# A change to a kernel

A Trainium2 kernel in raw Bass. Each change is traced through the code before it is run; then its result is given, and at the end why.

## The inputs

From the reference program:

~~~python
D_MODEL = 1024
BATCH = 1
SEQ = 256
DEPTH = 2
GRID_W = 64
CTX_LEN = 256
LN_EPS = 1e-5
D_CONV = 512
CONV_WIDTH = 31
N_Q_HEADS = 8
N_KV_HEADS = 2
HEAD_DIM = 64
WINDOW = 128
BLOCK = 128
ROPE_BASE = 10000.0
D_ATTN = N_Q_HEADS * HEAD_DIM
D_KV = N_KV_HEADS * HEAD_DIM
N_MLSTM_HEADS = 4
MLSTM_HEAD_DIM = 128
D_MLSTM = N_MLSTM_HEADS * MLSTM_HEAD_DIM
CHUNK = 64
N_GATE_COLS = 2 * 2 * N_MLSTM_HEADS
N_BRANCHES = 3
IN_SPLITS = (2 * D_CONV, D_ATTN, D_KV, D_KV, D_MLSTM, D_MLSTM, D_MLSTM, D_MLSTM, N_GATE_COLS, N_BRANCHES * D_MODEL)
D_IN = 2 * D_CONV + D_ATTN + 2 * D_KV + 4 * D_MLSTM + N_GATE_COLS + N_BRANCHES * D_MODEL
N_EXPERTS = 16
N_GROUPS = 4
EXPERTS_PER_GROUP = N_EXPERTS // N_GROUPS
TOP_K = 2
D_EXPERT = 512
kernel_name = "hybrid_conv_swa_mlstm_moe_dit"
_drawn_inputs = setup_inputs
def setup_inputs(seed: int = 0) -> dict:
    key = jax.random.key(seed)
    ks = iter(jax.random.split(key, 40))
    f32 = jnp.float32
    def nrm(shape, scale):
        return jax.random.normal(next(ks), shape, f32) * scale
    D = D_MODEL
    beta = (8.0 * DEPTH) ** -0.25
    f_bias = jnp.linspace(3.0, 6.0, N_MLSTM_HEADS, dtype=f32)
    ig_b = nrm((DEPTH, 2, N_MLSTM_HEADS), 0.1)
    fg_b = f_bias + nrm((DEPTH, 2, N_MLSTM_HEADS), 0.1)
    return {
        "x": nrm((BATCH, SEQ, D), 1.0),
        "c": nrm((BATCH, D), 1.0),
        "ctx": nrm((BATCH, CTX_LEN, D), 1.0),
        "c_ctx": nrm((D,), 1.0),
        "ln_in_g": 1.0 + nrm((D,), 0.02),
        "ln_in_b": nrm((D,), 0.02),
        "w_router": nrm((D, N_EXPERTS), D ** -0.5),
        "b_router": nrm((N_EXPERTS,), 0.01),
        "w_mod": nrm((DEPTH, D, 6 * D), D ** -0.5),
        "b_mod": nrm((DEPTH, 6 * D), 0.02),
        "w_in": nrm((DEPTH, D, D_IN), D ** -0.5),
        "conv_w": nrm((DEPTH, CONV_WIDTH, D_CONV), CONV_WIDTH ** -0.5),
        "conv_b": nrm((DEPTH, D_CONV), 0.02),
        "conv_ln_g": 1.0 + nrm((DEPTH, D_CONV), 0.02),
        "conv_ln_b": nrm((DEPTH, D_CONV), 0.02),
        "w_a_out": nrm((DEPTH, D_CONV, D), D_CONV ** -0.5),
        "attn_sink": nrm((DEPTH, N_Q_HEADS), 0.5),
        "w_b_out": nrm((DEPTH, D_ATTN, D), D_ATTN ** -0.5),
        "mlstm_gate_b": jnp.stack([ig_b, fg_b], axis=2),
        "mlstm_norm_g": 1.0 + nrm((DEPTH, D_MLSTM), 0.02),
        "w_c_out": nrm((DEPTH, D_MLSTM, D), D_MLSTM ** -0.5),
        "w_out": nrm((DEPTH, D, D), beta * D ** -0.5),
        "ln1_g": 1.0 + nrm((DEPTH, D), 0.02),
        "ln1_b": nrm((DEPTH, D), 0.02),
        "moe_w_gu": nrm((DEPTH, N_EXPERTS, D, 2 * D_EXPERT), D ** -0.5),
        "moe_w_dn": nrm((DEPTH, N_EXPERTS, D_EXPERT, D), beta * D_EXPERT ** -0.5),
        "ln2_g": 1.0 + nrm((DEPTH, D), 0.02),
        "ln2_b": nrm((DEPTH, D), 0.02),
    }
def setup_inputs(seed=0):
    import zlib
    import numpy as np
    out = dict(_drawn_inputs(seed))
    spreads = {}
    factors = {'conv_b': 6.042,
     'conv_ln_g': 7.382,
     'conv_ln_b': 8.0,
     'attn_sink': 22.82,
     'mlstm_norm_g': 7.351}
    for name, (base, spread) in spreads.items():
        noise = np.random.default_rng([zlib.crc32(name.encode()), seed]).standard_normal(out[name].shape)
        drawn = base * np.exp(spread * noise) if base else spread * noise
        out[name] = __import__('jax').numpy.asarray(drawn.astype(out[name].dtype))
    for name, factor in factors.items():
        out[name] = (out[name] * factor).astype(out[name].dtype)
    return out
~~~

## The kernel

This version passes the check below. Parts that the changes do not touch are left out, as marked.

~~~python
from contextlib import ExitStack
import numpy as np
import concourse.bass as bass
from concourse import mybir
F32 = mybir.dt.float32
ALU = mybir.AluOpType
ACT = mybir.ActivationFunctionType
AX_X = mybir.AxisListType.X
P = 128
D = 1024
KD = D // P
DEPTH = 2
S_LAT, S_CTX = 256, 256
T = S_LAT + S_CTX
TT = T // P
# ... lines 16 to 21 left out
NE, NG, EPG, DE, TOP_K = 16, 4, 4, 512, 2
# ... lines 23 to 26 left out
K_SCALE = MH ** -0.5
# ... lines 28 to 42 left out
N_MOD = 6 * KD
# ... lines 44 to 64 left out
MOD_AT = 2 * max(len(group) for group in MOD_GROUPS[:SUMMED]) - 2
# ... lines 66 to 78 left out
    return sum(len(halves) for halves in MOD_HALVES[:g + 1])
# ... lines 80 to 89 left out
assert sum(len(halves_at_merge(0, j)) for j in range(KD)) == len(MOD_HALVES[SUMMED])
# ... lines 91 to 108 left out
def spread_copies(layer, kind, i):
    done = []
    for group in range(len(SPREAD_GATES[layer]) // SPREAD_KEPT[layer]):
        last = (SPREAD_KEPT[layer] * (group + 1) - 1, KD - 1)
# ... lines 113 to 168 left out
NORM_TILES = [TT] + [token_tiles(l) for l in range(DEPTH) for which in range(2)]
def norm_tiles(w):
    return sum(NORM_TILES[:w])
def norm_steps(w):
    return sum(tiles if x == 2 * DEPTH - 1 else tiles // 2 for x, tiles in enumerate(NORM_TILES[:w]))
# ... lines 174 to 201 left out
def psum_order():
    order = [("c",), ("prep",)]
    order += [("tr1", 0, h, k) for h in range(2) for k in FIRST_K] + [("modt", 0)]
    for l in range(DEPTH):
# ... lines 206 to 217 left out
        order += [("mv", l, 0, h) for h in range(TT // 2)]
        order += [("mv", l, 1, 0), ("mean_parts", l), ("mv", l, 1, 1), ("mean", l)]
# ... lines 220 to 230 left out
        order += [("cols", l)]
# ... lines 232 to 249 left out
        order += [("scores", l)]
        order += [("nat", l, t, c) for t in range(nt // 2 - 1, nt) for c in range(2)]
        order += [("g2", l, c) for c in range(nt) if l]
# ... lines 253 to 258 stand in the diff
        if b is None:
            b, turn = turn % ROTATED, turn + 1
        place[key] = (b, uses[b])
        uses[b] += 1
# ... lines 263 to 300 left out
def build(nc, a, out):
    order, place = psum_order()
    with ExitStack() as ctx:
        def sb(name, shape):
            return ctx.enter_context(nc.sbuf_tensor(name, shape, F32))
        H = sb("H", [P, TT, D])
# ... lines 307 to 325 left out
        before = consts[:, 1, 2 * S_LAT + 3 * P:2 * S_LAT + 4 * P]
        ident = sb("ident", [P, P])
# ... lines 328 to 343 left out
        eps = sb("eps", [P, 1])
# ... lines 345 to 347 left out
        st = sb("st", [P, TT, 12])
        mv = sb("mv", [P, TT, 2])
        sd = sb("sd", [P, TT])
        rstd = sb("rstd", [P, TT])
# ... lines 352 to 396 left out
        y_tok = [buf.rearrange("p a b -> p (a b)")[:, u * 2 * D:(u + 1) * 2 * D] for buf in (yab[:, :, :], arena[:, :, :])
                 for u in range(2)]
        routing = mqk[:, :, :].rearrange("p a b -> p (a b)")
# ... lines 400 to 410 left out
        r_pick = routing[:, o:o + 2 * TT * NE].rearrange("p (c t e) -> p c t e", c=2, t=TT)
        o += 2 * TT * NE
        r_blocks = routing[:, o:o + 2 * TT].rearrange("p (c t) -> p c t", c=2)
        o += 2 * TT
        r_place = routing[:, o:o + 2 * TT].rearrange("p (c t) -> p c t", c=2)
        assert o + 2 * TT <= 3 * D
        o = 3 * D
        table = routing[:, o:o + 3 * MAX_BLOCKS]
        o += 3 * MAX_BLOCKS
        no_row = routing[:, o:o + MAX_BLOCKS]
        o += MAX_BLOCKS
        x_row_f, y_row_f = routing[:, o:o + MAX_BLOCKS], routing[:, o + MAX_BLOCKS:o + 2 * MAX_BLOCKS]
# ... lines 423 to 436 left out
        g2_last = upad[:, :, :, :].rearrange("p a b c -> p (a b c)")[:, D:2 * D]
# ... lines 438 to 444 left out
        for x in range(2):
            staging[f"values{x}"] = values[:, x * D:(x + 1) * D]
            staging[f"context{x}"] = H[:, 2 + x, :]
        for x in range(3):
            staging[f"told{x}"] = routing[:, x * D:(x + 1) * D]
# ... lines 450 to 452 left out
        staging["bias"] = upad[:, :, :, :].rearrange("p a b c -> p (a b c)")[:, 0:D]
        staging["rows"] = upad[:, :, :, :].rearrange("p a b c -> p (a b c)")[:, D:2 * D]
# ... lines 455 to 457 left out
        ln_g, ln_b = ln_rows[:, 0:D], ln_rows[:, D:2 * D]
        def ln_rows_of(w):
            return (ln_g, ln_b) if w % 2 == 0 else g_rows
        g_rows = [qkT[:, 4:6, :].rearrange("p a b -> p (a b)"),
                  upad[:, :, :, :].rearrange("p a b c -> p (a b c)")[:, 0:D]]
# ... lines 463 to 465 left out
        mod_rows = upad[:, :, :, :].rearrange("p a b c -> p (a b c)")[:, 2 * TT * P:2 * TT * P + 512]
        upad_flat = upad[:, :, :, :].rearrange("p a b c -> p (a b c)")
        probs_buf = [[upad_flat[:, 0:T], upad_flat[:, T:2 * T]], [arena[:, 4, :], arena[:, 7, :]]]
        rden_buf = upad_flat[:, 3 * T:3 * T + 2 * P]
# ... lines 470 to 475 stand in the diff
        sum_bufs = [ln_rows[:, x * 512:(x + 1) * 512] for x in range(SUM_BUFS)]
        sum_rows = [values[:, 0:4 * 512].rearrange("p (k n) -> p k n", k=4), convT[:, :, :]]
        spread_rows = [[qkT[:, 4, :], qkT[:, 5, :], upad_flat[:, 3 * T:4 * T]],
                       [yab[:, 2 * x:2 * x + 2, S_LAT:T] for x in range(3)]]
# ... lines 480 to 485 left out
        def sem(name):
            return ctx.enter_context(nc.semaphore(name))
# ... lines 488 to 503 left out
        h_ready = sem("h_ready")
        ln_var, ln_std = sem("ln_var"), sem("ln_std")
# ... lines 506 to 534 left out
        quad_loaded = [sem(f"quad_tokens_loaded{u}") for u in range(2)]
        us_stored = [sem(f"token_rows_stored{t}") for t in range(TT)]
        route_row_loaded, routed = sem("routing_constants_loaded"), sem("slot_rows_ready")
        y_stored = [sem(f"block_output_stored{u}") for u in range(2)]
# ... lines 539 to 544 stand in the diff
        def wait_ready(eng, *key):
            eng.wait_ge(ready[place[key][0]], place[key][1] + 1)
        def wait_bank(pe, *key):
            if place[key][1] > 0:
                pe.wait_ge(drained[place[key][0]], place[key][1])
        def wait_drained(eng, *key):
            eng.wait_ge(drained[place[key][0]], place[key][1] + 1)
# ... lines 552 to 563 left out
        def drained_of(*key):
            return drained[place[key][0]]
        pairs_done = [0, len(attention_pairs(0))]
        blk_base = [sum(n_blocks[:l]) for l in range(DEPTH)]
        quad_base = [sum(n_quads[:l]) for l in range(DEPTH)]
# ... lines 569 to 578 left out
        def quads_before(l, u):
            return sum((n - 1 + u) // 2 for n in n_quads[:l])
        def stores_before(l, u):
            return sum((n + 1 - u) // 2 for n in n_blocks[:l])
# ... lines 583 to 684 left out
        def _(sp):
            def load(key):
# ... lines 687 to 717 left out
                for dst, src in pairs:
                    sp.dma_start(dst, src).then_inc(loaded[s], 16)
            def load_when_free(key):
                n = index[key]
                if key == ("a", 1, 0):
                    for t in range(2):
                        sp.wait_ge(gathered[t], 16)
                if n >= NS:
                    sp.wait_ge(stream[n - NS][1], stream[n - NS][2])
# ... lines 727 to 731 left out
            def wait_stage_free(l, name):
                if name.startswith("values") and l == 0:
                    sp.wait_ge(summed, len(MOD_HALVES[SUMMED]))
                elif name.startswith("values"):
                    wait_ready(sp, "hv", l, len(UNITS) - 1, token_tiles(l) // 2 - 1)
                elif name.startswith("context"):
                    wait_ready(sp, "tr1", l, 1, KD // 2 - 1)
                elif name == "band":
                    sp.wait_ge(s_ready, pairs_done[l] + len(attention_pairs(l)))
                elif name == "norm_g":
                    wait_head_norm(sp, l, NORMED)
                elif name.startswith("yab"):
                    wait_ready(sp, "yb", l, KD - 1)
                elif name.startswith("uT"):
                    wait_ready(sp, "nat", l, token_tiles(l) - 1, 1)
                elif name.startswith("told"):
                    wait_ready(sp, "table", l)
                elif name == "consts0":
                    wait_ready(sp, "router", l, token_tiles(l) // 2 - 1)
                elif name == "consts1":
                    wait_ready(sp, "count", l)
                elif name in ("gain", "bias"):
                    sp.wait_ge(rows_used, 2 * l + 2)
                elif name == "rows":
                    wait_ready(sp, "scores", l)
                elif l and name in ("arena2", "arena3"):
                    wait_ready(sp, *out_keys(l)[-1])
                else:
                    sp.wait_ge(quads_ready[1], quad_base[l] + 1)
                    for t in range(token_tiles(l)):
                        sp.wait_ge(us_stored[t], 16 * (l + 1))
            def stage(l, n):
# ... lines 764 to 768 left out
                else:
                    sp.wait_ge(w_loaded[(n - stages) % NX], 16 * (NE * l + 2 + (n - stages) // NX))
                sp.dma_start(staging[name], expert_parts(l)[x][e]).then_inc(w_staged[name], 16)
# ... lines 772 to 777 left out
            def load_expert(l):
                parts = expert_parts(l)
                for x in range(NX):
                    n = index[("expert", l, x // 2)]
                    if x % 2 == 0:
                        sp.wait_ge(stream[n - NS][1], stream[n - NS][2])
                    sp.dma_start(ring[:, n % NS, (x % 2) * D:(x % 2 + 1) * D], parts[x][0]).then_inc(w_loaded[x], 16)
                for n in range(STAGES_EARLY[l] + 4, N_STAGED):
                    stage(l, n)
            for dst, src in first_small:
                sp.dma_start(dst, src).then_inc(c_rows_loaded, 16)
            keys = [key for key, _, _ in stream]
            at = 0
            while at < len(keys):
# ... lines 792 to 796 left out
                else:
                    load_when_free(key)
                    at += 1
                    if key == ("yc", l, 1):
# ... lines 801 to 810 stand in the diff
                sp.wait_ge(w_loaded[x], 16 * NE * DEPTH)
        @block.gpsimd
        def _(pool):
            def load_norm_rows(w):
# ... lines 815 to 828 left out
            def dispatch_and_collect(l):
# ... lines 830 to 880 left out
                for t in range(nt if l == 0 else 0):
                    pool.wait_ge(gathered[t], 16)
# ... lines 883 to 891 left out
            pool.dma_start(ln_g, a["ln_in_g"].partition_broadcast(P)).then_inc(ln_loaded, 16)
            pool.dma_start(ln_b, a["ln_in_b"].partition_broadcast(P)).then_inc(ln_loaded, 16)
# ... lines 894 to 931 left out
        def _(pe):
            def mm(dst, lhsT, rhs, start=True, stop=True):
                return nc.tensor.matmul(dst, lhsT, rhs, start=start, stop=stop)
            def done(ins, *key):
                ins.then_inc(ready_of(*key), 1)
# ... lines 937 to 960 left out
            for l in range(DEPTH):
# ... lines 962 to 1012 left out
                def transposes(which, h, ks=range(KD // 2)):
                    pe.wait_ge(h_ready, norm_tiles(2 * l + which) + 2 * h + 2)
# ... lines 1015 to 1188 left out
                    last = nc.tensor.transpose(bank("cols", l)[:, i * 64:(i + 1) * 64], src, ident[0:64, 0:64])
# ... lines 1190 to 1239 left out
                for j in range(KD):
                    cols = (j % 2) * P
# ... lines 1242 to 1270 left out
                def transposes_of_tile(t):
                    pe.wait_ge(h_ready, norm_tiles(2 * l + 1) + t + 1)
# ... lines 1273 to 1401 left out
                def hidden_transposes(b):
# ... lines 1403 to 1409 left out
                    for q in range(QUAD):
                        rows = slice(q * CAP, (q + 1) * CAP)
                        last = mm(hidden_bank(l, b)[rows, :], hid_blk[:, b % 2, rows], ident[:, :])
                    last.then_inc(hidT_ready, 1)
                def down(b, loads):
# ... lines 1415 to 1419 left out
                    for x in range(FT):
                        pe.wait_ge(w_loaded[KD + x], loads)
                        for q in range(QUAD):
                            last = mm(down_bank(l, b)[q * CAP:(q + 1) * CAP, :],
# ... lines 1424 to 1426 left out
                def add_to_tokens(b):
                    pe.wait_ge(down_drained, base + b + 1)
                    pe.wait_ge(to_token_ready, b + 1)
                    for t in range(nt):
                        for q in range(QUAD):
                            rows = slice(q * CAP, (q + 1) * CAP)
                            last = mm(token_bank(t, q), to_token[rows, b % 2, t * P:(t + 1) * P], y_blk[rows, b % 2, :],
# ... lines 1434 to 1460 left out
                    if b < nb:
                        up(b, (6, 7), loads)
                    if b:
                        down(b - 1, loads_before)
# ... lines 1465 to 1470 stand in the diff
        def _(act):
            chain = [0]
            def link(ins):
                chain[0] += 1
                ins.then_inc(act_chain, 1)
                act.wait_ge(act_chain, chain[0])
# ... lines 1477 to 1480 left out
            f(cT[:, :, MOD_AT:MOD_AT + 2], cT[:, :, MOD_AT:MOD_AT + 2], ACT.Silu).then_inc(c_ready, 1)
            def norm_std(w, h):
                act.wait_ge(ln_var, norm_steps(w) + h + 1)
                f(sd[:, 2 * h:2 * h + 2], mv[:, 2 * h:2 * h + 2, 1], ACT.Sqrt, bias=eps[:, :]).then_inc(ln_std, 1)
# ... lines 1485 to 1490 stand in the diff
                nt = token_tiles(l)
                n = nt * P
                def keep_rows(g):
                    act.wait_ge(mod_used, mod_uses(g))
                    if g:
                        wait_ready(act, "modt", g - 1)
                    f(mod_rows, psum[MOD_BANK][:, :], ACT.Copy).then_inc(mod_kept, 1)
                if l == 0:
                    norm_std(0, 1)
                    for h in range(2):
                        for k in FIRST_K[:2]:
                            wait_ready(act, "tr1", 0, h, k)
                            f(uT[:, 2 * k:2 * k + 2, h * 256:(h + 1) * 256],
                              bank("tr1", 0, h, k)[:, :].rearrange("p (c t) -> p c t", c=2), ACT.Copy)\
                                .then_inc(drained_of("tr1", 0, h, k), 1)
# ... lines 1506 to 1508 left out
                def modulate_later_tiles():
# ... lines 1510 to 1512 left out
                    for x in range(KD // 2, KD):
                        f(uT[:, x, 0:256], uT[:, x, 0:256], ACT.Identity, bias=fold[:, 0, 1, x, 0:1],
                          scale=fold[:, 0, 0, x, 0:1]).then_inc(later_latent_ready, 1)
                def modulate(which, h, k):
# ... lines 1517 to 1520 left out
                    for c in range(2):
                        x = 2 * k + c
                        last = f(uT[:, x, h * 256:(h + 1) * 256], bank(*key)[:, c * 256:(c + 1) * 256], ACT.Identity,
                                 bias=fold[:, 2 * l + which, 1, x, h:h + 1], scale=fold[:, 2 * l + which, 0, x, h:h + 1])
                    last.then_inc(drained_of(*key), 1)
                def norm_and_modulate(which):
                    w = 2 * l + which
                    tiles = nt if which else TT
                    if w == 2 * DEPTH - 1:
# ... lines 1530 to 1535 stand in the diff
                        if h and which == 0 and w:
                            norm_std(w, 1)
                        for k in range(KD // 2):
                            modulate(which, h, k)
                        if which:
                            if h == 0:
                                if tiles > 2:
                                    norm_std(w, 1)
                                f(table_row[:, :], eps[:, :], ACT.Sigmoid)
# ... lines 1545 to 1547 left out
                            f(router_rows[:, h * 256:(h + 1) * 256], bank("router", l, h)[:, 0:256], ACT.Copy)\
                                .then_inc(drained_of("router", l, h), 1)
                def natural(t):
                    for c in range(2):
                        wait_ready(act, "nat", l, t, c)
                        f(u_nat[:, t, :].rearrange("p (k r) -> p r k", k=KD)[:, c * 64:(c + 1) * 64, :],
                          bank("nat", l, t, c)[:, :].rearrange("p (r k) -> p r k", k=KD), ACT.Copy)\
                            .then_inc(drained_of("nat", l, t, c), 1)
# ... lines 1556 to 1560 left out
                for j in range(CT):
# ... lines 1562 to 1564 left out
                    f(arena[:, 4 + j % 2, 0:n], bank("gate", l, j)[:, 0:n], ACT.Sigmoid).then_inc(drained_of("gate", l, j), 1)
                wait_ready(act, "v", l)
                f(v_tok[:, :, :], bank("v", l)[:, :].rearrange("p (t d) -> p t d", t=TT), ACT.Copy)\
                    .then_inc(drained_of("v", l), 1)
                wait_ready(act, "ig", l)
                f(gate_sums, bank("ig", l)[:, :], ACT.Copy).then_inc(drained_of("ig", l), 1)
                for t in (4, 0, 1, 2, 3):
                    w = T if t >= 4 else n
                    wait_ready(act, "qk", l, t)
                    f(qkT[:, t, 0:w], bank("qk", l, t)[:, 0:w], ACT.Copy).then_inc(drained_of("qk", l, t), 1)
# ... lines 1575 to 1580 left out
                for t in range(8):
                    w = n if t < 4 else T
                    wait_ready(act, "mqk", l, t)
                    f(mqk[:, t, 0:w], bank("mqk", l, t)[:, 0:w], ACT.Copy,
                      scale=1.0 if t < 4 else K_SCALE).then_inc(drained_of("mqk", l, t), 1)
                def conv_copy(parts):
                    wait_ready(act, parts, l)
                    f(conv_kept[parts][:, 0:n], bank(parts, l)[:, 0:n], ACT.Copy).then_inc(drained_of(parts, l), 1)
                def values(c):
                    for h in range(TT // 2):
                        wait_ready(act, "mv", l, c, h)
                        key = ("mv", l, c, h)
                        f(mv_tok[:, 2 * h:2 * h + 2, 2 * c:2 * c + 2, 0:MH],
                          bank(*key)[:, :].rearrange("p (t g d) -> p t g d", t=2, g=2), ACT.Copy)\
                            .then_inc(drained_of(*key), 1)
                        if (c, h) == (1, 0):
                            conv_copy("mean_parts")
                def output_gates(c):
                    for h in range(nt // 2):
                        key = ("mo", l, c, h)
                        wait_ready(act, *key)
                        f(mo_tok[:, 2 * h:2 * h + 2, 2 * c:2 * c + 2, :],
                          bank(*key)[:, :].rearrange("p (t g d) -> p t g d", t=2, g=2), ACT.Copy if c else ACT.Sigmoid)\
                            .then_inc(drained_of(*key), 1)
# ... lines 1605 to 1607 left out
                f(grow[0:64, 3, :], grow[0:64, 2, :], ACT.Ln, bias=1.0).then_inc(gate_l, 1)
                values(1)
                act.wait_ge(gate_m, l + 1)
                f(grow[0:64, 6, :], grow[0:64, 4, :], ACT.Exp, scale=-1.0).then_inc(gate_em, 1)
                wait_drained(act, "mean", l)
                f(sq[:, :, 0:n], convT[:, :, 0:n], ACT.Square).then_inc(sq_ready, 1)
# ... lines 1614 to 1617 left out
                f(yab[:, 0, 0:n], bank("var", l)[:, 0:n], ACT.Sqrt, bias=eps[:, :]).then_inc(drained_of("var", l), 1)
                act.wait_ge(scaled_ready, l + 1)
                for j in range(CT):
                    f(yab[:, j, 0:n], convT[:, j, 0:n], ACT.Silu, bias=smallT[:, l, N_MOD + 8 + j:N_MOD + 9 + j],
                      scale=smallT[:, l, N_MOD + 4 + j:N_MOD + 5 + j]).then_inc(ya_ready, 1)
                pairs = attention_pairs(l)
                def probs(i):
# ... lines 1625 to 1627 left out
                    for u in range(2):
                        f(probs_buf[i % 2][u][:, k0:k1], bank("S", l, i, u)[:, k0:k1], ACT.Exp, scale=A_SCALE,
                          bias=a_neg[:, i % 4, u:u + 1], accum_out=a_sum[:, (i // 2) % 2, 2 * p + u:2 * p + u + 1])\
                            .then_inc(drained_of("S", l, i, u), 1)
                    f(a_ez[:, (i // 2) % 2, 2 * p:2 * p + 2], a_z[:, i % 4, :], ACT.Exp).then_inc(p_exp, 1)
                def keep_spread(group):
# ... lines 1634 to 1636 left out
                    f(rows, src if l == 0 else src.rearrange("p (x t) -> p x t", x=2), ACT.Copy).then_inc(spread_kept, 1)
# ... lines 1638 to 1641 left out
                for i in range(len(pairs) + 4):
                    if 0 <= i - 2 < len(pairs):
# ... lines 1644 to 1648 left out
                        for u in range(2):
                            wait_ready(act, "PT", l, m, u)
                            f(pT_buf[(m // 2) % 2][:, k0 // P:k1 // P, (2 * u + p) * P:(2 * u + p + 1) * P],
                              bank("PT", l, m, u)[:, k0:k1].rearrange("p (k q) -> p k q", q=P), ACT.Copy)\
                                .then_inc(drained_of("PT", l, m, u), 1)
                    if 2 <= i < len(pairs):
                        probs(i)
                    if i % 2 == 0 and 0 <= i - 4 < len(pairs):
                        x = i // 2 - 2
                        wait_ready(act, "PV", l, x)
                        f(rden_buf, bank("PV", l, x)[:, 2 * P:4 * P], ACT.Copy).then_inc(rden_kept, 1)
# ... lines 1660 to 1664 left out
                for i in range(len(UNITS)):
# ... lines 1666 to 1671 left out
                    for s in range(TT):
                        if s < nt:
                            last = f(w_buf[:, 4 * (i % 2) + s, s * P:(s + 1) * P], tri_buf[:, i % 2, s, :], ACT.Exp,
                                     bias=gate_cols[:, s, r:r + 1])
                        for t0, t1 in scan_ranges(s, d, n):
                            last = f(w_buf[:, 4 * (i % 2) + s, t0:t1], qkT[:, i % 4, t0:t1], ACT.Exp,
                                     bias=gate_cols[:, s, r:r + 1])
# ... lines 1679 to 1690 left out
                f(hsq[:, 0:nt], hacc[:, 0:nt], ACT.Square).then_inc(hsq_ready, 1)
# ... lines 1692 to 1695 left out
                for j in range(spread, KD):
                    if j == spread + 1:
                        for h in range(NH):
                            wait_ready(act, "yc", l, h)
                            f(yc[:, h, 0:n], bank("yc", l, h)[:, 0:n], ACT.Copy).then_inc(drained_of("yc", l, h), 1)
                    if j >= gate_slots(l):
                        wait_drained(act, "yc_", l, j - gate_slots(l))
                    for b, key in enumerate(BRANCHES):
                        wait_ready(act, key, l, j)
                        f(gate_of(l, j, b), bank(key, l, j)[:, 0:n], ACT.Sigmoid)\
                            .then_inc(drained_of(key, l, j), 1)
                def gate_rows(which):
                    for c in range(nt // 2 * 2):
# ... lines 1709 to 1711 left out
                        f(dst[:, (c % 2) * 512:(c % 2 + 1) * 512], bank(*key)[:, :], ACT.Copy)\
                            .then_inc(drained_of(*key), 1)
# ... lines 1714 to 1718 left out
                f(r_sc[:, 0:nt, :], bank("scores", l)[:, 0:nt * NE].rearrange("p (t e) -> p t e", t=nt),
                  ACT.Sigmoid).then_inc(drained_of("scores", l), 1)
# ... lines 1721 to 1726 left out
                def quad_copy(p, i):
# ... lines 1728 to 1730 left out
                    f(xT_blk[:, p % 2, 4 * i:4 * i + 4, :], quad_bank(l, p, i)[:, :].rearrange("p (k t) -> p k t", k=4), ACT.Copy)\
                        .then_inc(quads_drained[i], 1)
                def hidden_copy(b):
# ... lines 1734 to 1736 left out
                    f(hT_blk[:, b % 2, :], hidden_bank(l, b), ACT.Copy).then_inc(hidT_drained, 1)
                def silu(b):
# ... lines 1739 to 1742 left out
                    f(gated_blk[:, b % 2, :], up_bank(l, b)[:, P:2 * P], ACT.Copy).then_inc(silu_ready, 1)
                def output(b):
                    act.wait_ge(down_ready, base + b + 1)
                    u = b % 2
                    if l:
                        if b >= 2:
                            act.wait_ge(block_added, QUAD * (b - 1))
                        f(y_blk[:, u, :], down_bank(l, b), ACT.Copy).then_inc(down_drained, 1)
# ... lines 1751 to 1753 left out
                    f(y_blk[:, u, :], down_bank(l, b), ACT.Copy, scale=w_slot[:, b:b + 1]).then_inc(down_drained, 1)
                f(table_row[:, :], eps[:, :], ACT.Silu)
# ... lines 1756 to 1768 left out
                if l == 0:
                    for u in range(2):
                        act.wait_ge(y_stored[u], 16 * stores_before(l + 1, u))
                    def gather_tile(t):
                        act.dma_start(y_tok[t], ys[TOP_K * QUAD * P * t:TOP_K * QUAD * P * (t + 1), :].rearrange("(p r) d -> p (r d)", p=P))\
                            .then_inc(gathered[t], 16)
                    for t in range(nt):
                        gather_tile(t)
# ... lines 1777 to 1784 stand in the diff
            chain = [0]
            def link(ins):
                chain[0] += 1
                ins.then_inc(dve_chain, 1)
                dve.wait_ge(dve_chain, chain[0])
            v.memset(wrouter[:, :, NE:], 0.0)
            v.memset(eps[:, :], EPS)
# ... lines 1792 to 1801 left out
            v.tensor_copy(cT[:, :, MOD_AT:MOD_AT + 2], bank("c")[:, 0:16].rearrange("p (c k) -> p k c", c=2))\
                .then_inc(drained_of("c"), 1)
            def statistics(t):
                v.bn_stats(st[:, t, 0:6], H[:, t, 0:512])
                link(v.bn_stats(st[:, t, 6:12], H[:, t, 512:1024]))
# ... lines 1807 to 1813 stand in the diff
                link(v.reciprocal(rstd[:, 2 * h:2 * h + 2], sd[:, 2 * h:2 * h + 2]))
                for t in pair:
                    v.tensor_scalar(H[:, t, :], H[:, t, :], mv[:, t, 0:1], rstd[:, t:t + 1], ALU.subtract, ALU.mult)\
                        .then_inc(h_ready, 1)
            def norm_tile(t):
                v.bn_aggr(mv[:, t, :], st[:, t, :]).then_inc(ln_var, 1)
                dve.wait_ge(ln_std, norm_steps(2 * DEPTH - 1) + t + 1)
                link(v.reciprocal(rstd[:, t:t + 1], sd[:, t:t + 1]))
                v.tensor_scalar(H[:, t, :], H[:, t, :], mv[:, t, 0:1], rstd[:, t:t + 1], ALU.subtract, ALU.mult)\
                    .then_inc(h_ready, 1)
            def gain_and_bias(w, t):
# ... lines 1825 to 1828 left out
                dve.wait_ge(h_ready, norm_tiles(w) + t // 2 * 2 + 2)
                link(v.scalar_tensor_tensor(H[:, t, :], H[:, t, :], ALPHA, g_row, ALU.mult, ALU.mult))
                ins = v.scalar_tensor_tensor(H[:, t, :], b_row, ALPHA, H[:, t, :], ALU.mult, ALU.add)
# ... lines 1832 to 1836 left out
            def fold_norm(w, tiles=slice(0, KD)):
                l, which = divmod(w, 2)
                sh, sc = (SH1, SC1) if which == 0 else (SH2, SC2)
                scale = modT[:, l, sc + tiles.start:sc + tiles.stop, :]
                shift = modT[:, l, sh + tiles.start:sh + tiles.stop, :]
                g, b = (lnT[:, w, i, tiles].unsqueeze(2).broadcast_to([P, tiles.stop - tiles.start, 2]) for i in range(2))
                v.tensor_tensor(fold[:, w, 0, tiles, :], scale, g, ALU.mult)
                link(v.tensor_tensor(fold[:, w, 1, tiles, :], scale, b, ALU.mult))
# ... lines 1845 to 1851 left out
            v.tensor_copy(smallT[:, :, :], prep[:, 0:120].rearrange("p (l c) -> p l c", l=DEPTH))\
                .then_inc(drained_of("prep"), 1)
# ... lines 1854 to 1857 left out
            for l in range(DEPTH):
# ... lines 1859 to 1861 left out
                def modulation(g):
                    wait_ready(dve, "modt", g)
                    group = MOD_GROUPS[g]
                    cols = bank("modt", g)[:, 0:8 * len(group)].rearrange("p (j s c) -> p j s c", j=4, c=2)
                    runs = [s for s in range(len(group)) if s == 0 or group[s][1] != group[s - 1][1] + 1]
                    for s0, s1 in zip(runs, runs[1:] + [len(group)]):
                        m, u = group[s0]
                        x = slice(4 * u, 4 * (u + s1 - s0))
                        last = v.tensor_tensor(modT[:, m, x, :].rearrange("p (s j) c -> p j s c", j=4), cols[:, :, s0:s1, :],
                                               smallT[:, m, x].rearrange("p (s j) -> p j s", j=4).unsqueeze(3)
                                               .broadcast_to([P, 4, s1 - s0, 2]), ALU.add)
                    last.then_inc(drained_of("modt", g), 1)
# ... lines 1874 to 1887 left out
                def modulate(which):
                    dve.wait_ge(folded, 2 * l + which + 2 if l or which else 1)
                    tiles = nt if which else TT
                    for h in range(tiles // 2):
                        for k in range(KD // 2):
# ... lines 1893 to 1901 left out
                            last.then_inc(drained_of(*key), 1)
# ... lines 1903 to 1907 left out
                for j in range(CT):
                    wait_ready(dve, "val", l, j)
                    wait_drained(dve, "gate", l, j)
                    v.tensor_tensor(upad[:, j, 0:streams, PAD:PAD + S_LAT],
                                    bank("val", l, j)[:, 0:n].rearrange("p (s t) -> p s t", s=streams),
                                    arena[:, 4 + j % 2, 0:n].rearrange("p (s t) -> p s t", s=streams), ALU.mult)\
                        .then_inc(drained_of("val", l, j), 1)
# ... lines 1915 to 1917 left out
                if l == 0:
                    wait_ready(dve, "taps")
                    v.tensor_copy(cwT[:, :, :, :], bank("taps")[:, 0:8 * TAPS]
                                  .rearrange("p (l j w) -> p l j w", l=DEPTH, j=CT)).then_inc(drained_of("taps"), 1)
                    wait_drained(dve, "taps")
                wait_ready(dve, "igs", l)
                v.tensor_scalar(grow[:, 7, :], bank("igs", l)[:, :], gate_bias[:, l:l + 1], None, ALU.add)\
                    .then_inc(drained_of("igs", l), 1)
# ... lines 1926 to 1979 left out
                v.tensor_tensor(convT[:, :, 0:n], convT[:, :, 0:n],
                                bank("mean", l)[:, 0:n].unsqueeze(1).broadcast_to([P, CT, n]), ALU.subtract)\
                    .then_inc(drained_of("mean", l), 1)
# ... lines 1983 to 2012 left out
                for i in range(len(pairs) + 4):
# ... lines 2014 to 2021 left out
                    if i % 2 == 0 and 0 <= i - 4 < len(pairs):
# ... lines 2023 to 2026 left out
                        v.tensor_tensor(yab[:, 4 + 2 * g:6 + 2 * g, qt * P:(qt + 1) * P],
                                        b[:, 0:2 * P].rearrange("p (j q) -> p j q", j=2),
                                        rden_buf.rearrange("p (j q) -> p j q", j=2), ALU.mult)\
                            .then_inc(drained_of("PV", l, x), 1)
                wait_ready(dve, "cols", l)
                v.tensor_copy(gate_cols[:, :, :], bank("cols", l)[:, :].rearrange("p (i r) -> p i r", i=8))\
# ... lines 2033 to 2112 left out
                def sum_half(x):
# ... lines 2114 to 2119 left out
                    for q in range(4):
                        for c in streams:
                            acc = sum_bufs[sum_of((m, u), c) % SUM_BUFS]
                            w, scale = sum_rows[at % 2][:, q, :], cT[:, 4 * half + q, MOD_AT + c:MOD_AT + c + 1]
# ... lines 2124 to 2131 left out
                for j in range(KD):
                    for b, (key, gkey) in enumerate((("ya", "bga"), ("yb", "bgb"), ("yc_", "bgc"))):
# ... lines 2134 to 2139 left out
                        v.tensor_tensor(dst, bank(key, l, j)[:, 0:n], gate_of(l, j, b), ALU.mult)\
                            .then_inc(drained_of(key, l, j), 1)
# ... lines 2142 to 2152 left out
                for key in out_keys(l):
# ... lines 2154 to 2163 left out
                    v.tensor_tensor(tmp, src, g, ALU.mult).then_inc(drained_of(*key), 1)
# ... lines 2165 to 2224 left out
                v.tensor_scalar(r_cnt[:, 0:(nt + 1) * NE], bank("count", l)[:, 0:(nt + 1) * NE], float(D_CONV), None,
                                ALU.mult).then_inc(drained_of("count", l), 1)
                wait_drained(dve, "count", l)
                total = r_cnt[:, nt * NE:(nt + 1) * NE]
# ... lines 2229 to 2265 left out
                v.tensor_tensor(in_block[:, :, 0:nt, :], from_block[:, :, 0:nt, 0:MAX_BLOCKS],
                                from_block[:, :, 0:nt, 1:step], ALU.subtract)
# ... lines 2268 to 2282 left out
                v.tensor_copy(table, bank("table", l)[:, 0:3 * MAX_BLOCKS]).then_inc(drained_of("table", l), 1)
# ... lines 2284 to 2297 left out
                for e in range(1, NE):
                    before_e = dve.value_load(blocks_to[0:1, e - 1:e], min_val=1, max_val=n_blocks[l])
                    for x in range(NX):
# ... lines 2301 to 2304 left out
                        v.tensor_copy(ring[:, n % NS, (x % 2) * D:(x % 2 + 1) * D], staging[stage_of(l, part)])\
# ... lines 2306 to 2308 left out
                def add_experts(t):
                    y = y_tok[t][:, 0:D]
                    if l:
                        dve.wait_ge(block_added, QUAD * n_blocks[l])
                        for half in range(2):
                            wait_drained(dve, "g2", l, half)
                        for q in range(QUAD):
# ... lines 2316 to 2329 stand in the diff
                            add_experts(t)
# ... lines 2331 to 2344 stand in the diff
def kernel(**inputs):
    import concourse.bacc as bacc
    from concourse.bass_utils import run_bass_kernel_spmd
    nc = bacc.Bacc("TRN2", target_bir_lowering=False, num_devices=1)
# ... lines 2349 to 2354 left out
    out = nc.dram_tensor("out", (1, S_LAT, D), F32, kind="ExternalOutput").ap()
# ... lines 2356 to 2358 left out
~~~

## The check

Each version is built for the chip and then run in the instruction-level simulator with its race detector on. The run must end, and the outputs must be finite and agree with the reference within bounds. A version can fail by a data race, a semaphore race, a deadlock, NaN or inf, wrong values, a read of memory that it has not written, or a refusal by the build. The simulator fills memory that was never written with NaN and refuses most reads of bytes that still belong to an earlier tile. The race detector takes semaphore waits and drains, with what follows from them, as order. Queue order serves between TensorE's matmuls and transposes, except in the row-tile case below; on another engine it does not order a compute instruction's write after an earlier compute instruction's read, whatever the distance. It also counts as data races, when nothing orders them, two engines on one PSUM bank and 32-partition quadrant, reads included; two matmuls from different row tiles of one tiling mode into one bank and quadrant; and two Pool instructions in which different Q7 cores both read or both write the same 16 partitions, the cores being counted from each operand's start partition. A wait on an engine's compute instruction covers its earlier compute instructions. Most reads of SBUF or PSUM bytes last written under another tensor's name are refused, padding included.

## Change 1, to the kernel above

~~~diff
--- before.py
+++ after.py
@@ -253,6 +253,7 @@
         order += [("count", l)]
         order += [("table", l)]
         order += [("g2", l, c) for c in range(nt) if l == 0]
+        order += [("ysum", l, c) for c in range(2) if l == 0]
     place, uses, turn = {}, [0] * ROTATED, 0
     for key in order:
         b = fixed_bank(key)
@@ -470,6 +471,7 @@
         pT_buf = [convT[:, :, :], arena[:, 0:4, :]]
         router_rows = upad[:, :, :, :].rearrange("p a b c -> p (a b c)")[:, 2 * TT * P:2 * TT * P + T]
         hacc = convT[:, :, :].rearrange("p t (h d) -> p t h d", h=NH)
+        unread = routing[:, 0:D]
         hsq = arena[:, 0:TT, :].rearrange("p t (h d) -> p t h d", h=NH)
         yc = qkT
         sig = mqk
@@ -539,6 +541,7 @@
         routing_steps = sem("routing_steps_done")
         to_token_ready, block_added = sem("block_to_token_ready"), sem("block_added_to_tokens")
         gathered = [sem(f"outputs_gathered{t}") for t in range(TT)]
+        experts_added, means_ready = sem("experts_added_to_tile"), sem("tile_means_ready")
         dve_chain, act_chain, out_sent = sem("dve_chain"), sem("act_chain"), sem("out_sent")
         def bank(*key):
             return psum[place[key][0]]
@@ -801,10 +804,11 @@
                         stage_early(l)
                     if key == ("out", l, 3):
                         stage_first_parts(l)
-            for t in range(2):
-                sp.wait_ge(h_ready, sum(NORM_TILES) - 1 + t)
-                sp.dma_start(out[0, t * P:(t + 1) * P, :], H[:, t, :]).then_inc(out_sent, 16)
-            sp.wait_ge(out_sent, 32)
+            for x in range(4):
+                t, cols = x // 2, slice(x % 2 * 512, x % 2 * 512 + 512)
+                sp.wait_ge(h_ready, sum(NORM_TILES) - 1 + x)
+                sp.dma_start(out[0, t * P:(t + 1) * P, cols], H[:, t, cols]).then_inc(out_sent, 16)
+            sp.wait_ge(out_sent, 64)
             for u in range(2):
                 sp.wait_ge(quad_loaded[u], 16 * quads_before(DEPTH, u))
             for x in range(NX):
@@ -1465,6 +1469,13 @@
                 pe.wait_ge(down_drained, base + nb)
                 if l == 0:
                     gate_rows(1, G2)
+                    pe.wait_ge(gathered[1], 16)
+                    for c in range(2):
+                        wait_bank(pe, "ysum", l, c)
+                        for pick in range(2):
+                            o = pick * D + c * 512
+                            last = mm(bank("ysum", l, c)[:, :], ident[:, :], y_tok[1][:, o:o + 512], pick == 0, pick == 1)
+                        done(last, "ysum", l, c)
                 else:
                     add_to_tokens(nb - 1)
         @block.scalar
@@ -1485,6 +1496,16 @@
             def norm_std_of_tile(t):
                 act.wait_ge(ln_var, norm_steps(2 * DEPTH - 1) + t + 1)
                 f(sd[:, t:t + 1], mv[:, t:t + 1, 1], ACT.Sqrt, bias=eps[:, :]).then_inc(ln_std, 1)
+            means = [0]
+            def tile_mean_and_squares(t):
+                total, squares, minus_mean = (st[:, t, x:x + 1] for x in range(3))
+                link(f(unread, H[:, t, :], ACT.Copy, accum_out=total))
+                f(mv[:, t, 0:1], total, ACT.Copy, scale=1.0 / D)
+                f(minus_mean, total, ACT.Copy, scale=-1.0 / D).then_inc(means_ready, 1)
+                means[0] += 1
+                act.wait_ge(means_ready, means[0])
+                link(f(unread, H[:, t, :], ACT.Square, bias=minus_mean, accum_out=squares))
+                return squares
             act.wait_ge(consts_set, 1)
             norm_std(0, 0)
             for l in range(DEPTH):
@@ -1530,6 +1551,10 @@
                         for t in range(tiles):
                             norm_std_of_tile(t)
                     elif w:
+                        if w == 2:
+                            act.wait_ge(experts_added, 1)
+                            squares = tile_mean_and_squares(0)
+                            link(f(mv[:, 0, 1:2], squares, ACT.Copy, scale=1.0 / D))
                         norm_std(w, 0)
                     act.wait_ge(folded, w + 2 if w else 1)
                     for h in range(tiles // 2):
@@ -1777,8 +1802,9 @@
                     act.wait_ge(rows_used, 2 * l + 2)
                     gate_rows(1)
             for t in range(2):
-                act.wait_ge(ln_var, norm_steps(2 * DEPTH) + t + 1)
-                f(sd[:, t:t + 1], mv[:, t:t + 1, 1], ACT.Sqrt, bias=eps[:, :]).then_inc(ln_std, 1)
+                act.wait_ge(experts_added, TT + t + 1)
+                squares = tile_mean_and_squares(t)
+                f(sd[:, t:t + 1], squares, ACT.Sqrt, bias=eps[:, :], scale=1.0 / D).then_inc(ln_std, 1)
         @block.vector
         def _(dve):
             v = nc.vector
@@ -1807,7 +1833,7 @@
                 return v.bn_aggr(mv[:, t, :], st[:, t, :])
             def norm_half(w, h):
                 pair = (2 * h, 2 * h + 1)
-                for t in pair:
+                for t in pair[1:] if (w, h) == (2, 0) else pair:
                     last = statistics(t)
                 last.then_inc(ln_var, 1)
                 dve.wait_ge(ln_std, norm_steps(w) + h + 1)
@@ -2316,14 +2342,24 @@
                             cols = slice(q * 2 * P, (q + 1) * 2 * P)
                             last = v.tensor_tensor(y[:, cols], token_bank(t, q), g2_last[:, cols], ALU.mult)
                         link(last)
-                        link(v.tensor_tensor(H[:, t, :], H[:, t, :], y, ALU.add))
+                        v.tensor_tensor(H[:, t, :], H[:, t, :], y, ALU.add).then_inc(experts_added, 1)
                         return
-                    dve.wait_ge(gathered[t], 16 * (l + 1))
-                    link(v.tensor_tensor(y, y, y_tok[t][:, D:2 * D], ALU.add))
                     for c in range(2):
                         wait_drained(dve, "g2", l, 2 * (t // 2) + c)
-                    link(v.tensor_tensor(y, y, g_rows[t // 2], ALU.mult))
-                    link(v.tensor_tensor(H[:, t, :], H[:, t, :], y, ALU.add))
+                    if t == 1:
+                        for c in range(2):
+                            cols = slice(c * 512, (c + 1) * 512)
+                            wait_ready(dve, "ysum", l, c)
+                            v.tensor_tensor(y[:, cols], bank("ysum", l, c)[:, :], g_rows[0][:, cols], ALU.mult)\
+                                .then_inc(drained_of("ysum", l, c), 1)
+                        for c in range(2):
+                            wait_drained(dve, "ysum", l, c)
+                    else:
+                        dve.wait_ge(gathered[t], 16 * (l + 1))
+                        link(v.tensor_tensor(y, y, y_tok[t][:, D:2 * D], ALU.add))
+                        link(v.tensor_tensor(y, y, g_rows[t // 2], ALU.mult))
+                    v.tensor_tensor(H[:, t, :], H[:, t, :], y, ALU.add).then_inc(experts_added, 1)
+                    dve.wait_ge(experts_added, t + 1)
                 if l < DEPTH - 1:
                     for h in range(nt // 2):
                         for t in (2 * h, 2 * h + 1):
@@ -2331,14 +2367,17 @@
                         norm_half(2 * l + 2, h)
             for t in range(2):
                 add_experts(t)
-                statistics(t).then_inc(ln_var, 1)
             dve.wait_ge(ln_loaded, 32 * (2 * DEPTH + 1))
             for t in range(2):
-                dve.wait_ge(ln_var, norm_steps(2 * DEPTH) + t + 1)
+                dve.wait_ge(experts_added, TT + t + 1)
+                dve.wait_ge(means_ready, t + 2)
                 link(v.scalar_tensor_tensor(H[:, t, :], H[:, t, :], mv[:, t, 0:1], ln_g, ALU.subtract, ALU.mult))
                 dve.wait_ge(ln_std, norm_steps(2 * DEPTH) + t + 1)
                 link(v.reciprocal(rstd[:, t:t + 1], sd[:, t:t + 1]))
-                v.scalar_tensor_tensor(H[:, t, :], H[:, t, :], rstd[:, t:t + 1], ln_b, ALU.mult, ALU.add).then_inc(h_ready, 1)
+                for c in range(2):
+                    cols = slice(c * 512, (c + 1) * 512)
+                    v.scalar_tensor_tensor(H[:, t, cols], H[:, t, cols], rstd[:, t:t + 1], ln_b[:, cols], ALU.mult, ALU.add)\
+                        .then_inc(h_ready, 1)
 INPUTS = ["x", "c", "ctx", "c_ctx", "ln_in_g", "ln_in_b", "w_router", "b_router", "w_mod", "b_mod", "w_in", "conv_w",
           "conv_b", "conv_ln_g", "conv_ln_b", "w_a_out", "attn_sink", "w_b_out", "mlstm_gate_b", "mlstm_norm_g",
           "w_c_out", "w_out", "ln1_g", "ln1_b", "moe_w_gu", "moe_w_dn", "ln2_g", "ln2_b"]
~~~

### Trace

1. Hunks in order.
- `psum_order`: two new keys `("ysum", 0, c)` after the layer-0 `g2` keys, each taking a rotated PSUM bank.
- `unread = routing[:, 0:D]`: a scrap view of `mqk`, 1024 columns.
- New semaphores `experts_added` and `means_ready`.
- SP output: four DMAs of [128, 512] replace two of [128, 1024]. The `h_ready` waits are `sum(NORM_TILES) - 1 + x`, and `out_sent` goes to 64.
- PE: at the end of layer 0 it waits for `gathered[1]` and adds the two picks of tile 1 through `ident` into the `ysum` banks.
- ACT: `tile_mean_and_squares(t)` reads `H[:, t, :]` twice and writes `st[:, t, 0:3]`, `mv[:, t, 0:1]` and `unread`. It is used for tile 0 of norm 2 and for both tiles of the last norm.
- DVE `norm_half`: skips tile 0 at (2, 0).
- DVE `add_experts`: `experts_added` increments, and tile 1 from `ysum`.
- DVE tail: `statistics` and its `ln_var` increment go. Waits on `experts_added` and `means_ready` come in, and the last write is split into halves.

2. PSUM keys. The PE reads `y_tok[1]` at columns 0:512 and 1024:1536 for c=0, and at 512:1024 and 1536:2048 for c=1. The DVE writes `y[:, 0:512]` only after `wait_ready(dve, "ysum", l, 0)`, and the c=1 matmuls read no column of 0:512. Each output is 512 fp32, one 2 KiB bank, with start on pick 0 and stop on pick 1. `wait_bank` guards reuse, and the DVE increments `drained_of("ysum", l, c)` once per key. `fixed_bank` is left out, so whether these keys rotate is not visible. Both operands are in SBUF and the output is in PSUM, which is legal for TensorE.

3. Could `gathered[1]` stall the PE? The gathers are issued on ACT in `if l == 0:` after `y_stored`. The PE has already issued its last block and `gate_rows(1, G2)` before this wait. Nothing printed makes ACT's gather wait for `ysum`. The removed DVE wait on `gathered[1]` follows from the PE's wait through `ready` of `ysum`. No cycle appears in the printed lines.

4. `unread`. Columns 0:1024 of `routing` are also `staging["told0"]`, filled by SP and copied to `ring` by the DVE. ACT writes `unread` after `experts_added` reaches 1 (norm 2) or 5 (the tail). Both increments come from DVE compute instructions later than the staging copies, and a wait on an engine's compute instruction covers its earlier compute instructions. The two writes of `unread` within one call are separated by `link`, and the second is linked too before ACT's later `mqk` copies.

5. Norm 2, tile 0. The DVE does `H += y` with `experts_added` = 1, and ACT waits for 1. The Copy accumulates `total` and is linked. `mv[:, 0, 0:1]` and `minus_mean` follow, `means_ready` becomes 1, and ACT waits for 1. The Square gives the sum of (H - mean)², linked, and `mv[:, 0, 1:2]` = squares / 1024, linked. Then `norm_std(2, 0)` waits for `ln_var`, which `bn_aggr` of tile 1 increments.
Does the DVE touch `H[:, 0, :]` early? In `norm_half` it waits for `ln_std` at `norm_steps(w) + h + 1` before its in-place `tensor_scalar`, and ACT increments `ln_std` only after the linked Square. That place is ordered.

6. Counts of the tail. `NORM_TILES` is [4, 4, 4, 2, 2], with sum 16. `norm_steps(4)` is 2+2+2+2 = 8, so the tail waits for `ln_std` 9 and 10, and ACT adds one for each tile. `h_ready` stands at 14 before the tail; the four half writes bring 15, 16, 17, 18, and SP waits for 15, 16, 17, 18. `experts_added` gets 4 in layer 0 and then 5 and 6; both engines wait for TT + t + 1 = 5 and 6. `out_sent` reaches 4 × 16 = 64. All of these agree.

7. Does anything hold the DVE's first tail write until ACT has finished with `H[:, t, :]`? For t=0 the ACT sequence is:
- `act.wait_ge(experts_added, 5)`
- the Copy of `H[:, 0, :]` into `unread`, linked
- the scale into `mv[:, 0, 0:1]`
- `minus_mean`, with `.then_inc(means_ready, 1)`, making 2
- `act.wait_ge(means_ready, 2)`
- `f(unread, H[:, t, :], ACT.Square, bias=minus_mean, accum_out=squares)`, which reads all 1024 columns of `H[:, 0, :]`
- the link wait, then Sqrt with `ln_std` becoming 9.

The DVE sequence is:
- `dve.wait_ge(experts_added, 5)`
- `dve.wait_ge(means_ready, 2)`
- `link(v.scalar_tensor_tensor(H[:, t, :], H[:, t, :], mv[:, t, 0:1], ln_g, ALU.subtract, ALU.mult))`, which writes all 1024 columns of `H[:, 0, :]`
- only then `dve.wait_ge(ln_std, 9)`.

`means_ready` = 2 is posted by the instruction before the Square. The same value releases both the Square on ACT and the in-place write on the DVE.

8. Can another wait order the pair? The Square signals through `act_chain`, which no printed DVE line waits for, and through Sqrt's `ln_std`, which the DVE waits for after the write. In the other direction, ACT waits for no DVE event between `means_ready` and the Square. The engines have separate instruction streams and synchronise only through semaphores, as the Trainium skill's architecture overview states. The read and the write are thus unordered. The old tail had no such reader: the DVE's `bn_stats` read `H`, and its `ln_var` wait stood before the write.

9. Tile 1: `means_ready` goes to 3, the DVE waits for 3, and the Square of `H[:, 1, :]` is again free against the write. Through the per-lane timing the Square may also sum values already centred and scaled by `ln_g`, which would spoil the variance. That is a consequence of the same race.

10. Remaining places. Output DMA x=0 reads columns 0:512 while the DVE writes 512:1024, which are disjoint. The two halves read `rstd` after its link. `st[:, t, 0:3]` is rewritten by ACT after `experts_added`, which covers the DVE's earlier `bn_aggr`. The DVE's next `bn_stats` of tile 0 follows its wait for `ln_std`.

11. Weighing. Counts and bank handling hold in the printed lines, and no cycle or unwritten read was found. The fault is the unordered pair in the tail: ACT's Square reading `H[:, t, :]` against the DVE's in-place `scalar_tensor_tensor`, both freed by `means_ready` at t + 2. No schedule supplies the missing order, so the race detector is expected to report it. Wrong variance would rank behind it.

Verdict before the run: it fails with a data race (chance of passing: 3 in 100).

### Result

The version failed with a data race.

~~~text
RaceCondition: Single-core race (core 0)
WRITE(H) without proper synchronization with prior op READ(H) which is Activation instruction #848, but this WRITE is only synchronized with Activation instructions through #847.
Prior Instruction I-14014 : ACT Activation wait:S[tile_means_ready]>=2 out=[dt.float32@mqk_set:[[4096, 128], [1, 1024]], dt.float32@st_set+1:[[48, 128], [1, 1]]] in=[dt.float32@H_set:[[4096, 128], [1, 1024]], dt.float32@st_set+2:[[48, 128], [1, 1]], 1, 0] func=ActivationFunctionType.Square  update:S[act_chain]++1
Current Instruction I-17912 : DVE TensorScalarPtr wait:S[tile_means_ready]>=2 out=[dt.float32@H_set:[[4096, 128], [1, 1024]]] in=[dt.float32@H_set:[[4096, 128], [1, 1024]], dt.float32@mv_set:[[8, 128], [1, 1]], dt.float32@mo_tok_set:[[2048, 128], [1, 1024]]] op0=AluOpType.subtract reverse0=False op1=AluOpType.mult reverse1=False apply_transpose=False is_tensor_scalar_addr=False is_scalar_tensor_tensor=True is_tensor_tensor_scan=False negate_second_output=False  update:S[dve_chain]++1
~~~

## Trying a fix

Step 7 found it: I-14014 is its Square for t=0, I-17912 the in-place write, both released at `tile_means_ready` 2. #847 is `minus_mean`, #848 the Square. Centring into free `y_tok[t]` keeps the overlap; `H` is then written after `ln_std`, also for tile 1.

~~~diff
--- before.py
+++ after.py
@@ -2372,10 +2372,10 @@
                 dve.wait_ge(experts_added, TT + t + 1)
                 dve.wait_ge(means_ready, t + 2)
-                link(v.scalar_tensor_tensor(H[:, t, :], H[:, t, :], mv[:, t, 0:1], ln_g, ALU.subtract, ALU.mult))
+                link(v.scalar_tensor_tensor(y_tok[t][:, 0:D], H[:, t, :], mv[:, t, 0:1], ln_g, ALU.subtract, ALU.mult))
                 dve.wait_ge(ln_std, norm_steps(2 * DEPTH) + t + 1)
                 link(v.reciprocal(rstd[:, t:t + 1], sd[:, t:t + 1]))
                 for c in range(2):
                     cols = slice(c * 512, (c + 1) * 512)
-                    v.scalar_tensor_tensor(H[:, t, cols], H[:, t, cols], rstd[:, t:t + 1], ln_b[:, cols], ALU.mult, ALU.add)\
+                    v.scalar_tensor_tensor(H[:, t, cols], y_tok[t][:, cols], rstd[:, t:t + 1], ln_b[:, cols], ALU.mult, ALU.add)\
                         .then_inc(h_ready, 1)
 INPUTS = ["x", "c", "ctx", "c_ctx", "ln_in_g", "ln_in_b", "w_router", "b_router", "w_mod", "b_mod", "w_in", "conv_w",
~~~

Until `ln_std` 9 or 10 the DVE now only reads `H`; Sqrt follows the linked Square, so the later writes are ordered. The scratch `y_tok[t][:, 0:D]` was last read by the `experts_added` addition, which the DVE waits for, and the centring is linked before the halves read it. Counts and space stay the same. The remaining risk is a left-out user of `yab` or a hidden fault later in the tail, which looks small. Chance of passing: 91 in 100.

The patched version passed the check.

The run confirms that the patched version passes the check, and it was not run on a chip. The patch cures the fault: the norm in the tail no longer writes `H[:, t, :]` until the DVE has waited for `ln_std`, and the centring may still run beside the Square. It gives up nothing of the change except that the centred rows now occupy `y_tok[t][:, 0:D]`. The same two lines serve tile 1, and no run tested that tile's part alone.

## Why change 1 failed

By the check's statement, a wait on an engine's compute instruction covers that instruction and its earlier compute instructions, not a later one. The DVE's wait for `means_ready` at `t + 2` thus covers `minus_mean`, but not the Square behind it, which still reads `H[:, t, :]`. Before the change, the statistics' reads of `H` were the DVE's own `bn_stats`, and its wait for `ln_var` stood before the in-place write. ACT then read only `mv` and `eps` in the tail. On a chip the Square could sum overwritten values and spoil the variance (not run).

The trace in hindsight. The forecast before the first run was right. Steps 7 and 8 decided it, and they hold.

Recounted: `NORM_TILES` sums to 16, `norm_steps(4)` is 8, `ln_std` is awaited at 9 and 10, `h_ready` at 15 to 18, `experts_added` at 5 and 6, and `out_sent` at 64. The patch changes none of these counts.

Step 1 says that each `ysum` key takes a rotated bank, which the printed lines do not show; step 2 rightly left it open, since `fixed_bank` is not printed, and step 3's absence of a cycle rests partly on omitted lines. The patched version keeps both places and passes, so the check accepts them. Tile 1's race in step 9 follows from the same lines, but the message does not name it. The wrong variance of step 9 was not seen, as the detector's report is the only failure shown.

To carry over. When statistics move to another engine and the mean is signalled before the second pass over the data, check that any overwrite of that data is ordered after the last read, by a signal of that read or of something that follows its completion. The mean's signal covers the compute instruction that posts it and the compute instructions before it, but not the second pass behind it.
